# A change to a kernel

A Trainium2 kernel in Tile for eight cores. Each change is traced through the code before it is run; then its result is given, and at the end why.

## The inputs

From the reference program:

~~~python
D_MODEL = 1024
BATCH = 1
SEQ = 512
DEPTH = 1
HEAD_DIM = 64
A_HEADS = 4
A_VDIM = 2 * HEAD_DIM
B_HEADS = 8
B_KV_HEADS = 2
B_GROUP = B_HEADS // B_KV_HEADS
A_OUT = A_HEADS * A_VDIM
B_OUT = B_HEADS * HEAD_DIM
D_MIX = A_OUT + B_OUT
A_QK = A_HEADS * 2 * HEAD_DIM
B_Q = B_HEADS * HEAD_DIM
B_KV = B_KV_HEADS * HEAD_DIM
SPLITS = (A_QK, A_QK, A_OUT, B_Q, B_KV, B_KV)
D_IN_PROJ = sum(SPLITS)
Q_BLOCK = 128
GRID_W = 64
ROPE_THETA = 10000.0
EPS = 1e-6
N_EXPERTS = 32
TOP_K = 4
D_EXPERT = 1024
SWIGLU_LIMIT = 7.0
SWIGLU_ALPHA = 1.702
MOE_BLOCK = 256
kernel_name = "hymba_diffattn_axialgqa_moe_encoder"
_drawn_inputs = setup_float32
def setup_float32(seed: int = 0) -> dict:
    key = jax.random.key(0)
    ks = jax.random.split(key, 24)
    f = jnp.float32
    def nrm(k, shape, scale):
        return jax.random.normal(k, shape, f) * scale
    def gain(k, shape):
        return 1.0 + 0.02 * jax.random.normal(k, shape, f)
    L = DEPTH
    return {
        "x": jax.random.normal(ks[0], (BATCH, SEQ, D_MODEL), f),
        "norm1_g": gain(ks[1], (L, D_MODEL)),
        "w_in": nrm(ks[2], (L, D_MODEL, D_IN_PROJ), D_MODEL ** -0.5),
        "a_qnorm_g": gain(ks[3], (L, HEAD_DIM)),
        "a_knorm_g": gain(ks[4], (L, HEAD_DIM)),
        "a_lq1": nrm(ks[5], (L, HEAD_DIM), 0.1),
        "a_lk1": nrm(ks[6], (L, HEAD_DIM), 0.1),
        "a_lq2": nrm(ks[7], (L, HEAD_DIM), 0.1),
        "a_lk2": nrm(ks[8], (L, HEAD_DIM), 0.1),
        "a_subln_g": gain(ks[9], (L, A_VDIM)),
        "b_qnorm_g": gain(ks[10], (L, HEAD_DIM)),
        "b_knorm_g": gain(ks[11], (L, HEAD_DIM)),
        "w_out": nrm(ks[12], (L, D_MIX, D_MODEL), D_MIX ** -0.5),
        "norm2_g": gain(ks[13], (L, D_MODEL)),
        "router_w": nrm(ks[14], (L, D_MODEL, N_EXPERTS), D_MODEL ** -0.5),
        "router_b": nrm(ks[15], (L, N_EXPERTS), 0.01),
        "w_gate": nrm(ks[16], (L, N_EXPERTS, D_MODEL, D_EXPERT), D_MODEL ** -0.5),
        "b_gate": nrm(ks[17], (L, N_EXPERTS, D_EXPERT), 0.01),
        "w_up": nrm(ks[18], (L, N_EXPERTS, D_MODEL, D_EXPERT), D_MODEL ** -0.5),
        "b_up": nrm(ks[19], (L, N_EXPERTS, D_EXPERT), 0.01),
        "w_down": nrm(ks[20], (L, N_EXPERTS, D_EXPERT, D_MODEL), D_EXPERT ** -0.5),
        "b_down": nrm(ks[21], (L, N_EXPERTS, D_MODEL), 0.01),
    }
def setup_float32(seed=0):
    import zlib
    import numpy as np
    out = dict(_drawn_inputs(seed))
    spreads = {}
    factors = {'a_lq1': 98.944,
     'b_qnorm_g': 8.0,
     'b_knorm_g': 6.511,
     'b_gate': 8.0,
     'b_up': 23.065,
     'b_down': 8.0,
     'a_knorm_g': 3.071,
     'router_b': 2.729}
    for name, (base, spread) in spreads.items():
        noise = np.random.default_rng([zlib.crc32(name.encode()), seed]).standard_normal(out[name].shape)
        drawn = base * np.exp(spread * noise) if base else spread * noise
        out[name] = __import__('jax').numpy.asarray(drawn.astype(out[name].dtype))
    for name, factor in factors.items():
        out[name] = (out[name] * factor).astype(out[name].dtype)
    return out
def setup_inputs():
    return {k: jnp.asarray(v).astype(jnp.bfloat16) for k, v in setup_float32(0).items()}
~~~

## The kernel

This version passes the check below. Parts that the changes do not touch are left out, as marked.

~~~python
import math
import numpy as np
import concourse.bass as bass
import concourse.tile as tile
from concourse import mybir
F32 = mybir.dt.float32
I32 = mybir.dt.int32
F16 = mybir.dt.float16
BF16 = mybir.dt.bfloat16
ALU = mybir.AluOpType
ACTF = mybir.ActivationFunctionType
AX = mybir.AxisListType
E = mybir.EngineType
GROUPS = [list(range(8))]
CAP = 112
PACK = 256
NW = 16
EPS = 1e-6
# ... lines 19 to 24 left out
        "w_down": (None, ax, None, None),
        "b_gate": (None, ax, None),
        "b_up": (None, ax, None),
    }
def _tables():
    p = np.arange(128)
# ... lines 31 to 37 stand in the diff
    a1 = pos[:, :, None] * f1
    row, col = np.floor(pos / 64), pos % 64
    a2 = np.concatenate([row[:, :, None] * f2, col[:, :, None] * f2], -1)
    ang = np.stack([a1, a2], 2).astype(np.float32)
    rope = np.stack([np.cos(ang), np.sin(ang)], 1).reshape(128, 2 * 4 * 2 * 32)
    sel = np.zeros((128, 4, 64), np.float16)
    for t in range(4):
        sel[p, t, 4 * (p % 16) + t] = 1.0
    return c16, rope.astype(np.float32), sel.reshape(128, 256)
def kernel(tc, ins, outs):
    nc = tc.nc
    V, A, T, G, SP = nc.vector, nc.scalar, nc.tensor, nc.gpsimd, nc.sync
# ... lines 50 to 53 left out
    pid = nc.partition_id()
    x_in = ins["x"][0]
    out = outs[0][0]
    with (
        tc.sbuf_pool(name="w", bufs=NW) as wp,
        tc.sbuf_pool(name="const", bufs=1) as cp,
        tc.manual_schedule(engines={E.PE, E.Activation, E.DVE, E.SP, E.Pool}),
    ):
        pp_cm = tc.psum_pool(name="ps", bufs=8)
        psum = {"pool": pp_cm.__enter__()}
# ... lines 64 to 70 stand in the diff
        iota1 = c16[:, 256 : 256 + CAP]
        c32 = cp.tile([128, 256], F32, name="c32")
# ... lines 73 to 84 stand in the diff
        id16b = cp.tile([128, 128], BF16, name="id16b")
        xb = cp.tile([128, 512], F32, name="xb")
        g_all = cp.tile([128, 4, 32], F16, name="g_all")
        h2_all = cp.tile([128, 4, 2, 512], BF16, name="h2_all")
        order = []
        for what, e in (("gu", 0), ("gu", 1), ("d", 0), ("gu", 2), ("d", 1), ("d", 2), ("gu", 3), ("d", 3)):
            for b in range(2):
                if what == "gu":
                    order += [(n, e, b, (slice(2 * p, 2 * p + 2), slice(0, 512))) for n in ("w_gate", "w_up") for p in range(4)]
                else:
                    for c in range(2):
                        order += [("w_down", e, b, (slice(4 * p, 4 * p + 4), slice(256 * c, 256 * c + 256))) for p in range(2)]
        chunk = {}
        issued = []
        def after(d, i):
            tc.add_manual_dep(
                d.ins, i.ins.name, mybir.DependencyInfo(mybir.DependencyClass.Sync, mybir.DependencyReason.DATA), reason="pace",
            )
        def stream(n, gate=None):
            for _ in range(min(n, len(order) - len(issued))):
                name, e, half, (ks, ns) = order[len(issued)]
                if (name, e, half) not in chunk:
                    chunk[name, e, half] = wp.tile([128, 8, 512], BF16, tag="w", name="wchunk")
                t = chunk[name, e, half]
                src = ins[name][0, e].rearrange("(k p) n -> p k n", p=128)[:, :, half * 512 : half * 512 + 512]
                d = SP.dma_start(out=t[:, ks, ns], in_=src[:, ks, ns])
                if len(issued) >= DEPTH:
                    after(d, issued[-DEPTH])
                if gate is not None:
                    after(d, gate)
                    gate = None
                issued.append(d)
        tick = cp.tile([1, 8], F32, name="tick")
        def sent(i):
            return G.memset(tick[:, i : i + 1], 0.0)
        def warm(n):
            w = bank()
            for _ in range(n):
                T.matmul(w[:], lhsT=id16, rhs=wz[:], start=True, stop=True)
        A.preload_act_table_set("natural_log_exp_and_others")
        if True:
            ap_cm = tc.sbuf_pool(name="attn", bufs=1)
# ... lines 127 to 133 stand in the diff
            xv = x_in.rearrange("(p t) d -> p t d", t=4)
            A.dma_start(out=g1row[:], in_=ins["norm1_g"][0].rearrange("(k p) -> k p", p=128))
            SP.dma_start(out=c16[:], in_=c16_d[:])
            for t in range(4):
                SP.dma_start(out=x_sb[:, t, :], in_=xv[:, t, :])
            wv = ins["w_in"][0].rearrange("(k p) n -> p k n", p=128)
            o64 = pid * 64
            grp = (pid // 4) * 64
            hd2 = (pid // 2) * 128
            for c0, off, n in (
                (0, o64 + 512, 64),
                (64, grp + 2048, 64),
                (128, o64, 64),
                (192, o64 + 1536, 64),
                (256, hd2 + 1024, 128),
                (384, grp + 2176, 64),
            ):
                SP.dma_start(out=w_sb[:, :, c0 : c0 + n], in_=wv[:, :, bass.ds(off, n)])
            G.dma_start(out=rope[:], in_=rope_d[:].rearrange("p (a t v f) -> p a t v f", a=2, t=4, v=2))
# ... lines 153 to 177 stand in the diff
            T2 = ap_.tile([128, 2, 4, 2, 64], F32, name="T2")
            for i, sc in ((0, 1.0), (1, 0.125)):
                v2 = slice(2 * i, 2 * i + 2)
                G.tensor_scalar(out=gq[:, v2, :], in0=gain[:, v2, :], scalar1=sc, scalar2=0.0, op0=ALU.mult, op1=ALU.add)
                G.tensor_scalar(out=gs_[:, v2, 0:32], in0=gain[:, v2, 32:64], scalar1=-sc, scalar2=0.0, op0=ALU.mult, op1=ALU.add)
                G.tensor_scalar(out=gs_[:, v2, 32:64], in0=gain[:, v2, 0:32], scalar1=sc, scalar2=0.0, op0=ALU.mult, op1=ALU.add)
                for v in range(2):
                    for dst, gg, cs in ((T1, gq, 0), (T2, gs_, 1)):
                        G.tensor_tensor(
                            out=dst[:, i, :, v, :].rearrange("p t (h f) -> p t h f", h=2),
                            in0=gg[:, 2 * i + v, :].rearrange("p (h f) -> p h f", h=2).unsqueeze(1).to_broadcast([128, 4, 2, 32]),
                            in1=rope[:, cs, :, v, :].unsqueeze(2).to_broadcast([128, 4, 2, 32]),
# ... lines 190 to 195 stand in the diff
            w16 = ap_.tile([128, 8, 448], F16, name="w16")
            g1big = ap_.tile([128, 8, 128], BF16, name="g1big")
            qkT = ap_.tile([128, 2, 512], F16, name="qkT")
            va = ap_.tile([128, 4, 192], F16, name="va")
            xT = ap_.tile([128, 8, 512], BF16, name="xT")
            junk = ap_.tile([128, 1024], BF16, name="junk")
            ss1 = ap_.tile([128, 4], F32, name="ss1")
            rx = ap_.tile([128, 4], F32, name="rx")
            epsb = ap_.tile([128, 4], F32, name="epsb")
            V.tensor_copy(out=id16b[:], in_=id16)
            pcol = bank(BF16)
            T.transpose(pcol[:, 0:8], g1row[:], id16b[0:8, 0:8])
            A.copy(g1big[:], pcol[:, 0:8].unsqueeze(2).to_broadcast([128, 8, 128]))
            for t in range(4):
                pt = bank(BF16)
                for k in range(8):
                    T.transpose(pt[:, k * 128 : k * 128 + 128], x_sb[:, t, k * 128 : k * 128 + 128], id16b[:])
                dst, src = xT[:, :, t * 128 : t * 128 + 128], pt[:].rearrange("p (k n) -> p k n", k=8)
                V.tensor_copy(out=dst, in_=src)
                A.activation(junk[:], x_sb[:, t, :], ACTF.Square, accum_out=ss1[:, t : t + 1])
# ... lines 216 to 242 left out
            def rotate(i):
# ... lines 244 to 262 left out
                A.activation(s[:], s[:], ACTF.Exp, scale=-0.5)
                ra[i], s8[i] = a, s
            def finish_qk(i):
                qk16 = rp.tile([128, 4, 128], F16, name="qk16")
                V.tensor_tensor(
                    out=qk16[:].rearrange("p t (v f) -> p (t v) f", v=2),
                    in0=ra[i][:].rearrange("p (v f) -> p v f", v=8),
                    in1=s8[i][:].unsqueeze(2).to_broadcast([128, 8, 64]),
                    op=ALU.mult,
                )
                pt = bank(F16)
                for t in range(4):
                    T.transpose(pt[:, t * 128 : t * 128 + 128], qk16[:, t, :], id16)
                A.copy(qkT[:, i, :], pt[:, 0:512])
# ... lines 277 to 280 left out
            rotate(0)
            rotate(1)
            v_out(0, pv0)
            finish_qk(0)
            pv1 = v_proj(2)
            v_out(2, pv1)
# ... lines 287 to 295 stand in the diff
                cc.wait_inc(cc.sems[i], inc, acquire=[dst])
            units = [(t, br) for t in range(4) for br in range(2)]
            with tc.sbuf_pool(name="sm", bufs=4) as sp_:
                Ps, dens, PTs = {}, {}, {}
                for i in range(len(units) + 3):
                    if i < 8:
                        t, br = units[i]
                        b0 = br * 64
                        s_ps = bank()
                        T.matmul(s_ps[:], lhsT=qkT[b0 : b0 + 64, 1, t * 128 : t * 128 + 128], rhs=qkT[b0 : b0 + 64, 0, :], start=True, stop=True)
                        nm = sp_.tile([128, 1], F32, name="nm")
                        V.tensor_reduce(out=nm[:], in_=s_ps[:], axis=AX.X, op=ALU.max, negate=True)
                        P = sp_.tile([128, 512], F16, name="P")
                        den = sp_.tile([128, 1], F32, name="den")
                        A.activation(P[:], s_ps[:], ACTF.Exp, bias=nm[:], accum_out=den[:])
                        Ps[i], dens[i] = P, den
                    if 0 <= i - 2 < 8:
                        j = i - 2
                        pt = bank(F16)
                        for kt in range(4):
                            T.transpose(pt[:, kt * 128 : kt * 128 + 128], Ps[j][:, kt * 128 : kt * 128 + 128], id16)
                        PT = sp_.tile([128, 512], F16, name="PT")
                        V.tensor_copy(out=PT[:], in_=pt[:, 0:512])
                        V.reciprocal(out=dens[j][:], in_=dens[j][:])
                        PTs[j] = PT
                    if 0 <= i - 3 < 8:
                        j = i - 3
                        t, br = units[j]
                        c0, cn = (0, 128) if br == 0 else (128, 64)
# ... lines 325 to 332 stand in the diff
            ap_ = bp_cm.__enter__()
            pcol = bank(BF16)
            T.transpose(pcol[:, 0:73], rowp[0:73, :], id16b[0:73, 0:73])
# ... lines 336 to 433 stand in the diff
            pm_cm = tc.psum_pool(name="pm", bufs=2, reuse_waits="tile")
            psum["pool"] = pm_cm.__enter__()
            pa_cm = tc.psum_pool(name="pa", bufs=1, reuse_waits="tile")
            pa = pa_cm.__enter__()
# ... lines 438 to 454 stand in the diff
            for t in range(4):
                n = 4 - t
                T.matmul(
                    rk[:, 4 * (t + 1) : 20].rearrange("p (t e) -> p t e", e=4),
                    lhsT=ones16,
                    rhs=mask[:, t : t + 1, :].to_broadcast([128, n, 4]),
                    start=False, stop=t == 3, skip_group_check=True,
                )
            rank1 = mp.tile([128, 16], F32, name="rank1")
            rank16 = mp.tile([128, 16], F16, name="rank16")
# ... lines 465 to 476 stand in the diff
            G.memset(Sgp[:], 0.0)
            G.memset(yT[:], 0.0)
            tot = mp.tile([128, 4], F32, name="tot")
            V.tensor_copy(out=tot[:], in_=rk[:, 16:20])
            offf = mp.tile([128, 2], F32, name="offf")
            off_i = mp.tile([1, 2], I32, name="off_i")
            d2 = mp.tile([128, 1], F32, name="d2")
            G.tensor_scalar(out=offf[:], in0=tot[:, 0:2], scalar1=float(CAP), scalar2=0.0, op0=ALU.min, op1=ALU.add)
            G.tensor_tensor(out=offf[:, 1:2], in0=offf[:, 0:1], in1=offf[:, 1:2], op=ALU.add)
            G.tensor_copy(out=off_i[:], in_=offf[0:1, :])
            G.tensor_scalar(out=d2[:], in0=offf[:, 1:2], scalar1=float(CAP - PACK), scalar2=0.0, op0=ALU.add, op1=ALU.max)
            G.tensor_tensor(out=tot[:, 2:3], in0=tot[:, 2:3], in1=d2[:], op=ALU.add)
# ... lines 489 to 504 stand in the diff
            extra_i = mp.tile([1, 1], I32, name="extra_i")
            V.tensor_reduce(out=most[:], in_=tot[0:1, :], axis=AX.X, op=ALU.max)
            V.tensor_scalar(out=full[:], in0=iota1[0:1, 0:5], scalar1=float(CAP), scalar2=most[:], op0=ALU.mult, op1=ALU.is_lt)
            V.reduce_sum(out=extra[:], in_=full[:], axis=AX.X)
            V.tensor_copy(out=extra_i[:], in_=extra[:])
            xe = mp.tile([128, 8, 4, CAP], BF16, name="xe")
            for h in range(2):
                pg = gu
                for t, jj in [(t, jj) for t in range(4) for jj in range(4)] if h == 0 else [(t, jj) for jj in range(4) for t in range(4)]:
                    for e in range(4):
                        T.matmul(
                            pg[jj][:, e * CAP : e * CAP + CAP].shape_from_register(shp[e]),
                            lhsT=h2_all[:, t, h, jj * 128 : jj * 128 + 128],
                            rhs=S[:, t, e, :].shape_from_register(shp[e]),
                            start=t == 0 and e == 0, stop=t == 3 and e == 3, skip_group_check=True,
                        )
                for jj in range(4):
                    dst, src = xe[:, 4 * h + jj].rearrange("p e s -> p (e s)"), pg[jj][:, 0 : 4 * CAP]
                    g2 = colp[:, 64 + 4 * h + jj : 65 + 4 * h + jj]
                    if jj % 2:
                        A.activation(dst, src, ACTF.Copy, scale=g2)
                    else:
                        V.tensor_scalar(out=dst, in0=src, scalar1=g2, scalar2=None, op0=ALU.mult)
            ST = mp.tile([128, 3, 4, 128], F16, name="ST")
            mid = mp.tile([128, 4, 8, CAP], BF16, name="mid")
            n4 = 4 * CAP
            turn = [0]
            def next_pair():
                turn[0] ^= 2
                return gu[turn[0]], gu[turn[0] + 1]
# ... lines 535 to 538 left out
            def gate_up_mm(e, b, fill=False):
                pgate, pup = next_pair()
                for ps, w in ((pgate, wg[e, b]), (pup, wu[e, b])):
                    for k in range(8):
                        for j in range(4):
                            T.matmul(
# ... lines 545 to 552 left out
            def glu(e, b, pgate, pup):
                c0 = e * 8 + b * 4
# ... lines 555 to 557 left out
                def bias(c):
# ... lines 559 to 614 left out
            def down(n0, n, py, ks):
                w, c0 = wd[3, n0 // 512], n0 % 512
# ... lines 617 to 641 left out
            def finish(i, pc):
                n0, n = chunks[i]
                c0 = n0 % 256
# ... lines 645 to 649 left out
                for j in range(2):
# ... lines 651 to 655 left out
                    else:
                        A.copy(dst, src)
                send(cc, i, recv[i], part[i], rearrange="R (S a) t f -> S (R a) t f", sizes={"a": 16, "t": 4})
            def deliver(i):
                n0, n = chunks[i]
                h, c0 = n0 // 512, n0 % 512
                hs, cs = slice(64 * h, 64 * h + 64), slice(c0, c0 + n)
                pr = bank() if i < 2 else gu[(0, 0, p1, p1 + 1, p0)[i]]
                for t in range(4):
                    T.matmul(pr[hs, 0:n], lhsT=sel[:, 64 * t : 64 * t + 64], rhs=recv[i][:, t, :], start=t == 0, stop=t == 3)
                V.tensor_add(out=fin[hs, cs], in0=pr[hs, 0:n], in1=xb[hs, cs])
                q0 = c0 // 256 * 256
                quarter = fin_all[hs, 8 * q0 : 8 * q0 + 2048].rearrange("p (R f) -> p R f", R=8)
                send(cc, 5 + i, quarter[:, :, c0 - q0 : c0 - q0 + n], fin[hs, cs], repeat="R p f -> S p R f")
                if (n0 + n) % 256 == 0:
                    SP.dma_start(out=ov[:, :, n0 + n - 256 : n0 + n], in_=quarter)
            def again(e):
                e1 = bass.ds(e, 1)
                S0, Sg0 = S[:, :, 0, :], Sg3[:]
                xs, bg, bu, gb = y[0:CAP, 0, :], mid[0:CAP, 1].rearrange("p k s -> p (k s)")[:, 0:512], mid[0:CAP, 2].rearrange("p k s -> p (k s)")[:, 0:512], yT[0:CAP, 0:2, :].rearrange("p k s -> p (k s)")[:, 0:512]
# ... lines 676 to 682 stand in the diff
                    pt = bank(BF16)
                    for k in range(8):
                        T.transpose(pt[:, k * CAP : k * CAP + CAP], src[:, 128 * k : 128 * k + 128], id16b[0:CAP, 0:CAP])
                    V.tensor_copy(out=dst, in_=pt[:, 0 : 8 * CAP].rearrange("p (k s) -> p k s", k=8))
                for h in range(2):
                    for t in range(4):
                        T.matmul(spare_ps[h][0:CAP, :], lhsT=S[:, t, 0, :], rhs=h2_all[:, t, h, :], start=t == 0, stop=t == 3)
                    V.tensor_copy(out=xs[:, 512 * h : 512 * h + 512], in_=spare_ps[h][0:CAP, :])
                flip(xs, xe[:, :, 0, :])
                V.tensor_tensor(out=xe[:, :, 0, :], in0=xe[:, :, 0, :], in1=colp[:, 64:72].unsqueeze(2).to_broadcast([128, 8, CAP]), op=ALU.mult)
                for b in range(2):
                    load(0, "w_gate", b)
                    load(1, "w_up", b)
                    SP.dma_start(out=bg, in_=ins["b_gate"][0][e1, 512 * b : 512 * b + 512].rearrange("o n -> (o n)").partition_broadcast(CAP))
                    SP.dma_start(out=bu, in_=ins["b_up"][0][e1, 512 * b : 512 * b + 512].rearrange("o n -> (o n)").partition_broadcast(CAP))
                    for i in range(2):
                        for k in range(8):
                            T.matmul(spare_ps[i][0:CAP, :], lhsT=xe[:, k, 0, :], rhs=spare[i][:, k, :], start=k == 0, stop=k == 7)
                    V.tensor_tensor(out=gb, in0=spare_ps[0][0:CAP, :], in1=bg, op=ALU.add)
                    V.tensor_scalar(out=gb, in0=gb, scalar1=7.0, scalar2=None, op0=ALU.min)
                    A.activation(sg, gb, ACTF.Sigmoid, scale=1.702)
                    V.tensor_tensor(out=gb, in0=gb, in1=sg, op=ALU.mult)
                    V.tensor_tensor(out=ub, in0=spare_ps[1][0:CAP, :], in1=bu, op=ALU.add)
                    V.tensor_scalar(out=ub, in0=ub, scalar1=7.0, scalar2=-7.0, op0=ALU.min, op1=ALU.max)
                    V.scalar_tensor_tensor(out=xs[:, 512 * b : 512 * b + 512], in0=ub, scalar=1.0, in1=gb, op0=ALU.add, op1=ALU.mult)
                flip(xs, mid[:, 0])
                for b in range(2):
                    load(b, "w_down", b)
                    for k in range(8):
                        T.matmul(spare_ps[b][0:CAP, :], lhsT=mid[:, 0, k, :], rhs=spare[b][:, k, :], start=k == 0, stop=k == 7)
                    V.tensor_copy(out=xs[:, 512 * b : 512 * b + 512], in_=spare_ps[b][0:CAP, :])
                pst = bank(F16)
                for t in range(4):
                    T.transpose(pst[0:CAP, t * 128 : t * 128 + 128], Sg3[:, t, :], id16)
                V.tensor_copy(out=ST[0:CAP, 0].rearrange("p t m -> p (t m)"), in_=pst[0:CAP, 0:512])
                for q in range(3):
                    combine(spare_ps, 0, q, True, True, CAP)
                    for j in range(2):
                        V.tensor_add(out=half(q, j), in0=half(q, j), in1=spare_ps[j][:])
                combine(last, 0, 3, False, False, CAP)
            gate_up(0, 0)
            rounds = nc.values_load(extra_i[0:1, 0:1], min_val=0, max_val=5)
            gate_up(0, 1)
            off_a = offsets(A)
            gate_up(1, 0)
            down_t(0)
            gate_up(1, 1)
# ... lines 730 to 735 stand in the diff
            down_last(2)
            turn_back(0, [bank(BF16), bank(BF16)])
            turn_back(1, [t[:].bitcast(BF16) for t in gu[turn[0] ^ 2 : (turn[0] ^ 2) + 2]])
            early(0, [bank(), bank()])
            early(1, pair(pa))
            early(2, [bank(), bank()])
            last = pair(pa)
            for i in range(2):
                combine(last, i, 3, i == 0, False)
# ... lines 745 to 747 left out
            spare = [wp.tile([128, 8, 512], BF16, tag="w", name="spare") for _ in range(2)]
            spare_ps = gu[p0 : p0 + 2]
            with tc.If(rounds == 0, preferred_fallthrough_block=False) as few:
                pass
            with few.Else():
                r2 = rank16[:].rearrange("p (t e) -> p t e", e=4)[:, :, 2:3]
                V.tensor_scalar(out=r2, in0=r2, scalar1=d2[:], scalar2=None, op0=ALU.add)
                with tc.For_i(0, rounds, 1):
                    V.tensor_scalar(out=rank16[:], in0=rank16[:], scalar1=-float(CAP), scalar2=None, op0=ALU.add)
# ... lines 757 to 762 left out
            cc_cm = tc.collective(replica_groups=GROUPS, shared_outs=[recv_[:], fin_all[:]], sems=10)
            cc = cc_cm.__enter__()
# ... lines 765 to 774 left out
            every, first, second = range(8), range(4), range(4, 8)
# ... lines 776 to 800 left out
~~~

## The check

Each version is built for the chip and then run in the instruction-level simulator with its race detector on. The run must end, and the outputs must be finite and agree with the reference within bounds. A version can fail by a data race, a semaphore race, a deadlock, NaN or inf, wrong values, a read of memory that it has not written, or a refusal by the build. The simulator fills memory that was never written with NaN and refuses most reads of bytes that still belong to an earlier tile. Tile gives a tile its slot at its first write; tiles of one tag take their slots in the order in which the code first writes them, while other ready work may be reordered; a deadlock over slots is found when the kernel is built.

## Change 1, to the kernel above

~~~diff
--- before.py
+++ after.py
@@ -31,7 +31,8 @@
     ident = np.eye(128, dtype=np.float32)
     upper = (p[:, None] < p[None, :]).astype(np.float32)
     iota = np.broadcast_to(np.arange(1, CAP + 1, dtype=np.float32), (128, CAP))
-    c16 = np.concatenate([ident, upper, iota], axis=1).astype(np.float16)
+    blk = (p[:, None] // 16 == np.arange(8)[None, :]).astype(np.float32)
+    c16 = np.concatenate([ident, upper, iota, blk], axis=1).astype(np.float16)
     pos = (4 * p[:, None] + np.arange(4)[None, :]).astype(np.float32)
     f1 = (10000.0 ** (-(np.arange(0, 64, 2, dtype=np.float32) / 64))).astype(np.float32)
     f2 = (10000.0 ** (-(np.arange(0, 32, 2, dtype=np.float32) / 32))).astype(np.float32)
@@ -64,7 +65,7 @@
         def bank(dt=F32, n=None):
             n = n or (512 if dt == F32 else 1024)
             return psum["pool"].tile([128, n], dt, tag="bank", name="bank")
-        c16 = cp.tile([128, 256 + CAP], F16, name="c16")
+        c16 = cp.tile([128, 264 + CAP], F16, name="c16")
         id16, upper = c16[:, 0:128], c16[:, 128:256]
         ones_ = cp.tile([128, 128], F16, name="ones_")
         ones16 = ones_[:]
@@ -73,12 +74,12 @@
         id32, fold = c32[:, 0:128], c32[:, 128:256]
         rowp = cp.tile([74, 128], BF16, name="rowp")
         colp = cp.tile([128, 74], F32, name="colp")
-        rw = cp.tile([128, 8, 32], BF16, name="rw")
-        rw32 = cp.tile([128, 8, 32], F32, name="rw32")
+        rw = cp.tile([128, 4, 32], BF16, name="rw")
+        rw32 = cp.tile([128, 4, 32], F32, name="rw32")
         rb = cp.tile([128, 32], BF16, name="rb")
         xr = cp.tile([128, 512], BF16, name="xr")
         bd = cp.tile([32, 1024], BF16, name="bd")
-        lq = cp.tile([64, 4, 64], BF16, name="lq")
+        lq = cp.tile([128, 4, 64], BF16, name="lq")
         sel = cp.tile([128, 256], F16, name="sel")
         wz = cp.tile([128, 512], F16, name="wz")
         G.memset(wz[:], 0.0)
@@ -127,7 +128,7 @@
             ap_ = ap_cm.__enter__()
             x_sb = wp.tile([128, 4, 1024], BF16, tag="w", name="x_sb")
             w_sb = wp.tile([128, 8, 448], BF16, tag="w", name="w_sb")
-            wout = [wp.tile([128, 8, 512], BF16, tag="w", name="wout") for _ in range(2)]
+            wout = wp.tile([128, 8, 512], BF16, tag="w", name="wout")
             rope = ap_.tile([128, 2, 4, 2, 32], F32, name="rope")
             gain = ap_.tile([128, 4, 64], BF16, name="gain")
             g1row = ap_.tile([8, 128], BF16, name="g1row")
@@ -153,25 +154,22 @@
             for i, n in enumerate(("a_knorm_g", "b_knorm_g", "a_qnorm_g", "b_qnorm_g")):
                 G.dma_start(out=gain[:, i, :], in_=ins[n][0].partition_broadcast(128))
             wov = ins["w_out"][0].rearrange("(k p) n -> p k n", p=128)
-            for h in range(2):
-                SP.dma_start(out=wout[h][:], in_=wov[:, :, 512 * h : 512 * h + 512])
-            xrv = x_in[bass.ds(o64, 64), :]
+            half_d = pid % 2
+            SP.dma_start(out=wout[:], in_=wov[:, :, bass.ds(half_d * 512, 512)])
             small = [
                 (rowp[72:73, :], ins["a_subln_g"][:]),
                 (rowp[64:72, :], ins["norm2_g"][0].rearrange("(k p) -> k p", p=128)),
                 (rowp[0:32, :], ins["b_gate"][0].rearrange("e (j p) -> (e j) p", p=128)),
                 (rowp[32:64, :], ins["b_up"][0].rearrange("e (j p) -> (e j) p", p=128)),
             ]
-            small += [(lq[:, i, :], ins[n][0].partition_broadcast(64)) for i, n in enumerate(("a_lq1", "a_lq2", "a_lk1", "a_lk2"))]
-            small += [(rw[:], ins["router_w"][0].rearrange("(k p) n -> p k n", p=128))]
-            for h in range(2):
-                small.append((xr[64 * h : 64 * h + 64, :], xrv[:, 512 * h : 512 * h + 512]))
+            small += [(lq[:, i, :], ins[n][0].partition_broadcast(128)) for i, n in enumerate(("a_lq1", "a_lq2", "a_lk1", "a_lk2"))]
+            small += [(rw[:], ins["router_w"][0][bass.ds(half_d * 512, 512), :].rearrange("(k p) n -> p k n", p=128))]
             small += [(rb[:], ins["router_b"][0].partition_broadcast(128)), (bd[:], ins["b_down"][0]), (sel[:], sel_d[:])]
             for i, (dst, src) in enumerate(small):
                 SP.dma_start(out=dst, in_=src)
                 if i % 2:
                     stream(1)
-            stream(9)
+            stream(13)
             gq = ap_.tile([128, 4, 64], F32, name="gq")
             gs_ = ap_.tile([128, 4, 64], F32, name="gs_")
             T1 = ap_.tile([128, 2, 4, 2, 64], F32, name="T1")
@@ -190,6 +188,7 @@
                             op=ALU.mult,
                         )
             G.memset(ones_[:], 1.0)
+            G.tensor_copy(out=xr[:], in_=x_sb[:].rearrange("p t d -> p (t d)")[:, bass.ds(pid * 512, 512)])
             G.tensor_copy(out=id32, in_=id16)
             for h in range(2):
                 G.tensor_tensor(out=fold[:, 64 * h : 64 * h + 64], in0=id16[:, 0:64], in1=id16[:, 64:128], op=ALU.add)
@@ -287,9 +286,10 @@
             finish_qk(1)
             warm(4)
             rp_cm.__exit__(None, None, None)
-            o_send = cp.tile([128, 4, 192], F16, name="o_send")
-            o_recv = cp.tile([64, 8, 192], F16, name="o_recv")
-            cc_cm = tc.collective(replica_groups=GROUPS, shared_outs=[o_recv[:], h2_all[:], g_all[:]], sems=4)
+            lg_all = cp.tile([128, 4, 2, 33], F32, name="lg_all")
+            o_send = cp.tile([128, 4, 2, 192], F16, name="o_send")
+            o_recv = cp.tile([128, 8, 192], F16, name="o_recv")
+            cc_cm = tc.collective(replica_groups=GROUPS, shared_outs=[o_recv[:], h2_all[:], lg_all[:]], sems=4)
             cc = cc_cm.__enter__()
             def send(cc, i, dst, src, **pattern):
                 inc = cc.remote_dma_broadcast_einops(dst, src, remote_sem=cc.sems[i], **pattern)
@@ -325,8 +325,8 @@
                         o_ps = bank()
                         for kt in range(4):
                             T.matmul(o_ps[:, 0:cn], lhsT=PTs[j][:, kt * 128 : kt * 128 + 128], rhs=va[:, kt, c0 : c0 + cn], start=kt == 0, stop=kt == 3)
-                        A.activation(o_send[:, t, c0 : c0 + cn], o_ps[:, 0:cn], ACTF.Copy, scale=dens[j][:])
-            send(cc, 0, o_recv[:], o_send[:], rearrange="R (S a) t f -> S (a t) R f")
+                        A.activation(o_send[:, t, :, c0 : c0 + cn], o_ps[:, 0:cn].unsqueeze(1).to_broadcast([128, 2, cn]), ACTF.Copy, scale=dens[j][:])
+            send(cc, 0, o_recv[:], o_send[:].rearrange("p t h f -> p (t h) f"), rearrange="R p S f -> S p R f")
             stream(11, sent(0))
             ap_cm.__exit__(None, None, None)
             bp_cm = tc.sbuf_pool(name="rows", bufs=1, reuse_waits="tile")
@@ -336,98 +336,69 @@
             A.copy(colp[:, 0:73], pcol[:, 0:73])
             V.tensor_scalar(out=colp[:, 32:64], in0=colp[:, 32:64], scalar1=1.0, scalar2=None, op0=ALU.add)
             subg = colp[:, 72:73]
-            lp = cp.tile([64, 2, 64], F32, name="lp")
-            ls = cp.tile([64, 2], F32, name="ls")
-            neglam = cp.tile([64, 1], F32, name="neglam")
+            lp = cp.tile([128, 2, 64], F32, name="lp")
+            ls = cp.tile([128, 2], F32, name="ls")
+            neglam = cp.tile([128, 1], F32, name="neglam")
             V.tensor_tensor(out=lp[:], in0=lq[:, 0:2, :], in1=lq[:, 2:4, :], op=ALU.mult)
             V.reduce_sum(out=ls[:], in_=lp[:], axis=AX.X)
             A.activation(ls[:], ls[:], ACTF.Exp)
             V.tensor_sub(out=neglam[:], in0=ls[:, 1:2], in1=ls[:, 0:1])
             V.tensor_scalar(out=neglam[:], in0=neglam[:], scalar1=-0.2, scalar2=None, op0=ALU.add)
-            V.tensor_tensor(out=rw32[:], in0=rw[:], in1=colp[:, 64:72].unsqueeze(2).to_broadcast([128, 8, 32]), op=ALU.mult)
+            V.tensor_tensor(out=rw32[:], in0=rw[:], in1=colp[:, bass.ds(64 + half_d * 4, 4)].unsqueeze(2).to_broadcast([128, 4, 32]), op=ALU.mult)
             warm(12)
             junk = ap_.tile([128, 512], BF16, name="junk2")
-            od = ap_.tile([64, 4, 128], F32, name="od")
-            oc = ap_.tile([64, 4, 128], F16, name="oc")
-            sso = ap_.tile([64, 4], F32, name="sso")
+            od = ap_.tile([128, 4, 128], F32, name="od")
+            oc = ap_.tile([128, 4, 128], F16, name="oc")
+            sso = ap_.tile([128, 4], F32, name="sso")
             orv = o_recv[:].rearrange("p (h c) f -> p h c f", c=2)
             V.scalar_tensor_tensor(out=od[:], in0=orv[:, :, 1, 0:128], scalar=neglam[:], in1=orv[:, :, 0, 0:128], op0=ALU.mult, op1=ALU.add)
-            ob = ap_.tile([64, 8, 64], F16, name="ob")
+            ob = ap_.tile([128, 8, 64], F16, name="ob")
             A.copy(ob[:], o_recv[:, :, 128:192])
             for j in range(2):
-                A.activation(junk[0:64, j * 128 : j * 128 + 128], od[:, j, :], ACTF.Square, accum_out=sso[:, j : j + 1])
-                V.scalar_tensor_tensor(out=junk[0:64, 256 + j * 128 : 384 + j * 128], in0=od[:, 2 + j, :], scalar=1.0, in1=od[:, 2 + j, :], op0=ALU.mult, op1=ALU.mult, accum_out=sso[:, 2 + j : 3 + j])
+                A.activation(junk[:, j * 128 : j * 128 + 128], od[:, j, :], ACTF.Square, accum_out=sso[:, j : j + 1])
+                V.scalar_tensor_tensor(out=junk[:, 256 + j * 128 : 384 + j * 128], in0=od[:, 2 + j, :], scalar=1.0, in1=od[:, 2 + j, :], op0=ALU.mult, op1=ALU.mult, accum_out=sso[:, 2 + j : 3 + j])
             A.activation(sso[:], sso[:], ACTF.Ln, scale=1.0 / 128, bias=EPS)
             A.activation(sso[:], sso[:], ACTF.Exp, scale=-0.5, bias=math.log(0.8))
-            oT = ap_.tile([128, 8, 64], F16, name="oT")
+            oT = ap_.tile([128, 8, 128], F16, name="oT")
             ptt = bank(F16)
             for j in range(4):
-                T.transpose(ptt[:, j * 64 : 64 + j * 64], ob[:, 2 * j : 2 * j + 2, :].rearrange("p a f -> p (a f)"), id16[0:64, 0:64])
-            V.tensor_copy(out=oT[:, 4:8, :], in_=ptt[:, 0:256].rearrange("p (j n) -> p j n", j=4))
-            V.tensor_tensor(out=oc[:], in0=od[:], in1=sso[:].unsqueeze(2).to_broadcast([64, 4, 128]), op=ALU.mult)
+                T.transpose(ptt[:, j * 128 : 128 + j * 128], ob[:, 2 * j : 2 * j + 2, :].rearrange("p a f -> p (a f)"), id16)
+            V.tensor_copy(out=oT[:, 4:8, :], in_=ptt[:, 0:512].rearrange("p (j n) -> p j n", j=4))
+            V.tensor_tensor(out=oc[:], in0=od[:], in1=sso[:].unsqueeze(2).to_broadcast([128, 4, 128]), op=ALU.mult)
             y_ps = bank()
             def out_proj(j, first, last):
-                for h in range(2):
-                    T.matmul(y_ps[64 * h : 64 * h + 64, :], lhsT=oT[:, j, :], rhs=wout[h][:, j, :], start=first, stop=last)
+                T.matmul(y_ps[:], lhsT=oT[:, j, :], rhs=wout[:, j, :], start=first, stop=last)
             for j in range(4, 8):
                 out_proj(j, j == 4, False)
             ptt = bank(F16)
             for j in range(4):
-                T.transpose(ptt[:, j * 64 : j * 64 + 64], oc[:, j, :], id16[0:64, 0:64])
-            V.tensor_scalar(out=oT[:, 0:4, :], in0=ptt[:, 0:256].rearrange("p (j n) -> p j n", j=4), scalar1=subg, scalar2=None, op0=ALU.mult)
+                T.transpose(ptt[:, j * 128 : j * 128 + 128], oc[:, j, :], id16)
+            V.tensor_scalar(out=oT[:, 0:4, :], in0=ptt[:, 0:512].rearrange("p (j n) -> p j n", j=4), scalar1=subg, scalar2=None, op0=ALU.mult)
             for j in range(4):
                 out_proj(j, False, j == 3)
-            x1 = cp.tile([128, 512], F32, name="x1")
-            xT1 = ap_.tile([128, 4, 2, 64], F32, name="xT1")
+            x1 = ap_.tile([128, 512], F32, name="x1")
+            x1b = ap_.tile([128, 512], BF16, name="x1b")
+            lgm = ap_.tile([128, 33], F32, name="lgm")
+            xT1 = ap_.tile([128, 4, 128], F32, name="xT1")
+            h2v = h2_all[:].rearrange("p t h f -> p (t h) f")
             for q in range(2):
                 qs = slice(256 * q, 256 * q + 256)
                 V.tensor_add(out=x1[:, qs], in0=y_ps[:, qs], in1=xr[:, qs])
+                A.copy(x1b[:, qs], x1[:, qs])
+                send(cc, 1 + q, h2v[:, :, qs], x1b[:, qs], repeat="R p f -> S p R f")
             for q in range(2):
                 pxt = bank()
                 for j in range(2):
                     T.transpose(pxt[:, j * 128 : j * 128 + 128], x1[:, 256 * q + j * 128 : 256 * q + j * 128 + 128], id32)
-                V.tensor_copy(out=xT1[:, 2 * q : 2 * q + 2], in_=pxt[:, 0:256].rearrange("p (j h r) -> p j h r", j=2, h=2))
-            ss2 = ap_.tile([128, 1], F32, name="ss2")
-            A.activation(junk[:], x1[:], ACTF.Square, accum_out=ss2[:])
-            f_ps = bank()
-            T.matmul(f_ps[:, 0:1], lhsT=fold, rhs=ss2[:], start=True, stop=True)
-            r2 = ap_.tile([128, 1], F32, name="r2")
-            A.activation(r2[:], f_ps[:, 0:1], ACTF.Ln, scale=1.0 / 1024, bias=EPS)
-            A.activation(r2[:], r2[:], ACTF.Exp, scale=-0.5)
-            h2s = ap_.tile([128, 512], BF16, name="h2s")
+                V.tensor_copy(out=xT1[:, 2 * q : 2 * q + 2], in_=pxt[:, 0:256].rearrange("p (j r) -> p j r", j=2))
+            A.activation(junk[:], x1[:], ACTF.Square, accum_out=lgm[:, 32:33])
             l_ps = bank()
-            for q, j, h in [(q, j, h) for q in range(2) for j in (2 * q, 2 * q + 1) for h in range(2)]:
-                for o in range(2):
-                    T.matmul(l_ps[64 * o : 64 * o + 64, 0:32], lhsT=xT1[:, j, h], rhs=rw32[:, 4 * h + j, :], start=j == 0 and h == 0, stop=j == 3 and h == 1)
-            V.tensor_scalar(out=h2s[:], in0=x1[:], scalar1=r2[:], scalar2=None, op0=ALU.mult)
-            for h in range(2):
-                send(cc, 1 + h, h2_all[:, :, h, :], h2s[64 * h : 64 * h + 64, :], repeat="R (a t) f -> S (R a) t f", sizes={"a": 16, "t": 4})
-            lg = ap_.tile([128, 32], F32, name="lg")
-            V.scalar_tensor_tensor(out=lg[:], in0=l_ps[:, 0:32], scalar=r2[:], in1=rb[:], op0=ALU.mult, op1=ALU.add)
-            top = ap_.tile([128, 8], F32, name="top")
-            V.max(out=top[:], in_=lg[:])
-            ntop = ap_.tile([128, 1], F32, name="ntop")
-            V.tensor_scalar(out=ntop[:], in0=top[:, 0:1], scalar1=-1.0, scalar2=None, op0=ALU.mult)
-            ex = ap_.tile([128, 32], F32, name="ex")
-            A.activation(ex[:], lg[:], ACTF.Exp, bias=ntop[:])
-            A.preload_act_table_set("sigmoid_and_others")
-            em = ap_.tile([128, 32], F32, name="em")
-            gsum = ap_.tile([128, 1], F32, name="gsum")
-            V.scalar_tensor_tensor(out=em[:], in0=lg[:], scalar=top[:, 3:4], in1=ex[:], op0=ALU.is_ge, op1=ALU.mult, accum_out=gsum[:])
-            V.reciprocal(out=gsum[:], in_=gsum[:])
-            gt = ap_.tile([128, 32], F16, name="gt")
-            V.tensor_scalar(out=gt[:], in0=em[:], scalar1=gsum[:], scalar2=None, op0=ALU.mult)
-            send(cc, 3, g_all[:], gt[0:64, :], repeat="R (a t) f -> S (R a) t f", sizes={"a": 16, "t": 4})
+            for j in range(4):
+                T.matmul(l_ps[:, 0:32], lhsT=xT1[:, j], rhs=rw32[:, j, :], start=j == 0, stop=j == 3)
+            V.tensor_copy(out=lgm[:, 0:32], in_=l_ps[:, 0:32])
+            send(cc, 3, lg_all[:].rearrange("p t h f -> p (t h) f"), lgm[:], repeat="R p f -> S p R f")
             cc_cm.__exit__(None, None, None)
             stream(8, sent(1))
-            pgt = bank(F16)
-            T.transpose(pgt[0:32, 0:64], gt[0:64, :], id16[0:64, 0:64])
-            gT = ap_.tile([32, 64], F16, name="gT")
-            V.tensor_copy(out=gT[:], in_=pgt[0:32, 0:64])
-            pbd = bank()
-            for h in range(2):
-                T.matmul(pbd[64 * h : 64 * h + 64, :], lhsT=gT[:], rhs=bd[:, 512 * h : 512 * h + 512], start=True, stop=True)
-            V.tensor_add(out=xb[:], in0=pbd[:], in1=x1[:])
             bp_cm.__exit__(None, None, None)
         pp_cm.__exit__(None, None, None)
         with tc.sbuf_pool(name="moe", bufs=1, reuse_waits="tile") as mp, tc.sbuf_pool(name="moe2", bufs=2, reuse_waits="tile") as mp2:
@@ -438,17 +409,30 @@
             gu_cm = tc.psum_pool(name="gu", bufs=1, reuse_waits="tile")
             gu_ = gu_cm.__enter__()
             gu = [gu_.tile([128, 512], F32, name="gu%d" % i) for i in range(4)]
-            for t in gu:
-                V.memset(t[:], 0.0)
+            for i, t in enumerate(gu):
+                if i % 2:
+                    A.copy(t[:], wz[:])
+                else:
+                    V.memset(t[:], 0.0)
             warm(7)
-            gsel = mp.tile([128, 4, 4], F16, name="gsel")
-            V.tensor_copy(out=gsel[:], in_=g_all[:, :, bass.ds(pid * 4, 4)])
+            mine = bass.ds(pid * 4, 4)
+            lgs = mp.tile([128, 4, 33], F32, name="lgs")
+            lg = mp.tile([128, 4, 32], F32, name="lg")
+            r2 = mp.tile([128, 4], F32, name="r2")
+            top = mp.tile([128, 4, 8], F32, name="top")
+            V.tensor_tensor(out=lgs[:], in0=lg_all[:, :, 0, :], in1=lg_all[:, :, 1, :], op=ALU.add)
+            A.activation(r2[:], lgs[:, :, 32], ACTF.Ln, scale=1.0 / 1024, bias=EPS)
+            A.activation(r2[:], r2[:], ACTF.Exp, scale=-0.5)
+            V.tensor_tensor(out=lg[:], in0=lgs[:, :, 0:32], in1=r2[:].unsqueeze(2).to_broadcast([128, 4, 32]), op=ALU.mult)
+            V.tensor_tensor(out=lg[:], in0=lg[:], in1=rb[:].unsqueeze(1).to_broadcast([128, 4, 32]), op=ALU.add)
+            for t in range(4):
+                V.max(out=top[:, t, :], in_=lg[:, t, :])
             stream(len(order))
             wg = {k[1:]: v for k, v in chunk.items() if k[0] == "w_gate"}
             wu = {k[1:]: v for k, v in chunk.items() if k[0] == "w_up"}
             wd = {k[1:]: v for k, v in chunk.items() if k[0] == "w_down"}
             mask = mp.tile([128, 4, 4], F16, name="mask")
-            V.tensor_scalar(out=mask[:], in0=gsel[:], scalar1=0.0, scalar2=None, op0=ALU.is_gt)
+            V.tensor_tensor(out=mask[:], in0=lg[:, :, mine], in1=top[:, :, 3:4].to_broadcast([128, 4, 4]), op=ALU.is_ge)
             rk = bank()
             mv = mask[:].rearrange("p t e -> p (t e)")
             T.matmul(rk[:, 0:16], lhsT=upper, rhs=mv, start=True, stop=False, skip_group_check=True)
@@ -465,12 +449,27 @@
             gself = mp.tile([128, 16], F32, name="gself")
             cnt = mp.tile([1, 4], I32, name="cnt")
             V.tensor_scalar(out=cnt[:], in0=rk[0:1, 16:20], scalar1=1.0, scalar2=float(CAP), op0=ALU.max, op1=ALU.min)
-            V.scalar_tensor_tensor(out=rank16[:], in0=rk[:, 0:16], scalar=1.0, in1=mv, op0=ALU.add, op1=ALU.mult)
+            V.scalar_tensor_tensor(out=rank1[:], in0=rk[:, 0:16], scalar=1.0, in1=mv, op0=ALU.add, op1=ALU.mult)
             shp = [T.shape_register(e) for e in range(4)]
             T.move_shape(shp, [[(1, T.value_load(cnt[0:1, e : e + 1], min_val=1, max_val=CAP))] for e in range(4)])
-            A.copy(rank1[:], rank16[:])
-            A.copy(gself[:], gsel[:].rearrange("p t e -> p (t e)"))
-            S = mp.tile([128, 4, 4, CAP], BF16, name="S")
+            S = mp.tile([128, 4, 4, CAP], F16, name="S")
+            for t in range(4):
+                for e in range(4):
+                    c = 4 * t + e
+                    V.tensor_scalar(out=S[:, t, e, :], in0=iota1, scalar1=rank1[:, c : c + 1], scalar2=r2[:, t : t + 1], op0=ALU.is_equal, op1=ALU.mult)
+            ex = mp.tile([128, 4, 32], F32, name="ex")
+            em = mp.tile([128, 4, 32], F32, name="em")
+            gsum = mp.tile([128, 4], F32, name="gsum")
+            V.tensor_tensor(out=ex[:], in0=lg[:], in1=top[:, :, 0:1].to_broadcast([128, 4, 32]), op=ALU.subtract)
+            A.activation(ex[:], ex[:], ACTF.Exp)
+            A.preload_act_table_set("sigmoid_and_others")
+            V.tensor_tensor(out=em[:], in0=lg[:], in1=top[:, :, 3:4].to_broadcast([128, 4, 32]), op=ALU.is_ge)
+            V.tensor_tensor(out=em[:], in0=em[:], in1=ex[:], op=ALU.mult)
+            V.reduce_sum(out=gsum[:], in_=em[:], axis=AX.X)
+            V.reciprocal(out=gsum[:], in_=gsum[:])
+            V.tensor_tensor(out=g_all[:], in0=em[:], in1=gsum[:].unsqueeze(2).to_broadcast([128, 4, 32]), op=ALU.mult)
+            V.tensor_copy(out=gself[:].rearrange("p (t e) -> p t e", e=4), in_=g_all[:, :, mine])
+            V.tensor_copy(out=rank16[:], in_=rank1[:])
             Sgp = mp.tile([128, 4, 3 * CAP], F16, name="Sgp")
             Sg3 = mp.tile([128, 4, CAP], F16, name="Sg3")
             yT = mp.tile([128, 8, 3 * CAP], BF16, name="yT")
@@ -489,16 +488,28 @@
             def offsets(eng):
                 return [0] + [eng.value_load(off_i[0:1, i : i + 1], min_val=0, max_val=(i + 1) * CAP) for i in range(2)]
             off_g = offsets(G)
-            for t in range(4):
-                V.tensor_tensor(
-                    out=S[:, t], in0=iota1.unsqueeze(1).to_broadcast([128, 4, CAP]),
-                    in1=rank16[:, 4 * t : 4 * t + 4].unsqueeze(2).to_broadcast([128, 4, CAP]), op=ALU.is_equal,
-                )
             for e in range(4):
                 for t in range(4):
                     c = 4 * t + e
                     dst = Sgp[:, t, bass.ds(off_g[e], CAP)] if e < 3 else Sg3[:, t, :]
                     G.tensor_scalar(out=dst, in0=iota1, scalar1=rank1[:, c : c + 1], scalar2=gself[:, c : c + 1], op0=ALU.is_equal, op1=ALU.mult)
+            selo = mp.tile([128, 256], F16, name="selo")
+            blk1 = mp.tile([128, 1], F32, name="blk1")
+            G.tensor_copy(out=blk1[:], in_=c16[:, bass.ds(pid + 256 + CAP, 1)])
+            G.tensor_scalar(out=selo[:], in0=sel[:], scalar1=blk1[:], scalar2=0.0, op0=ALU.mult, op1=ALU.add)
+            def residual():
+                pgt = bank()
+                for t in range(4):
+                    T.matmul(pgt[0:32, 0:64], lhsT=g_all[:, t, :], rhs=selo[:, 64 * t : 64 * t + 64], start=t == 0, stop=t == 3)
+                gT = mp.tile([32, 64], F16, name="gT")
+                V.tensor_copy(out=gT[:], in_=pgt[0:32, 0:64])
+                pbd = bank()
+                for h in range(2):
+                    hs = slice(64 * h, 64 * h + 64)
+                    for t in range(4):
+                        T.matmul(pbd[hs, :], lhsT=selo[:, 64 * t : 64 * t + 64], rhs=h2_all[:, t, h, :], start=t == 0, stop=False)
+                    T.matmul(pbd[hs, :], lhsT=gT[:], rhs=bd[:, 512 * h : 512 * h + 512], start=False, stop=True)
+                A.copy(xb[:], pbd[:])
             most = mp.tile([1, 1], F32, name="most")
             full = mp.tile([1, 5], F32, name="full")
             extra = mp.tile([1, 1], F32, name="extra")
@@ -676,7 +687,8 @@
                 sg, ub = y[0:CAP, 1, 0:512], y[0:CAP, 1, 512:1024]
                 r4 = rank16[:].rearrange("p (t e) -> p t e", e=4)[:, :, e1]
                 V.tensor_tensor(out=S0, in0=iota1.unsqueeze(1).to_broadcast([128, 4, CAP]), in1=r4.to_broadcast([128, 4, CAP]), op=ALU.is_equal)
-                V.tensor_tensor(out=Sg0, in0=S0, in1=gsel[:, :, e1].to_broadcast([128, 4, CAP]), op=ALU.mult)
+                V.tensor_tensor(out=Sg0, in0=S0, in1=g_all[:, :, bass.ds(pid * 4 + e, 1)].to_broadcast([128, 4, CAP]), op=ALU.mult)
+                V.tensor_tensor(out=S0, in0=S0, in1=r2[:].unsqueeze(2).to_broadcast([128, 4, CAP]), op=ALU.mult)
                 def load(i, name, b):
                     SP.dma_start(out=spare[i][:], in_=ins[name][0][e1, :, 512 * b : 512 * b + 512].rearrange("o (k p) n -> p (o k) n", p=128))
                 def flip(src, dst):
@@ -730,6 +742,7 @@
             back(0)
             gate_up(2, 0)
             back(1)
+            residual()
             down_t(1)
             gate_up(2, 1)
             back(2)
~~~

### Trace

1. Hunks in order.
 - `_tables` appends `blk` (8 columns) to `c16`; its tile becomes 376 columns.
 - `rw` and `rw32` shrink to 4 k-blocks; `lq` grows to 128 partitions.
 - `wout` becomes one tile of tag "w" instead of two.
 - Loads: half of `w_out` and of `router_w` by `half_d = pid % 2`; `xrv` loads go; `stream(9)` becomes `stream(13)`.
 - Pool copies `xr` out of `x_sb`.
 - `lg_all` is new, `o_send` gains an h dimension, `o_recv` becomes 128 partitions; `cc` still has 4 semaphores.
 - The rows section works on 128 tokens × 512 columns, sends raw `x1b` (sems 1, 2) and partial logits plus a sum of squares (sem 3).
 - MoE: softmax and top-4 run on every core over all tokens; `r2` [128,4] is folded into `S`, now F16; `residual()` builds `xb`; `again` reads `g_all` and `r2`.

2. Constants. Columns are 128 + 128 + 112 + 8 = 376, the tile is 264 + 112 = 376. `c16[:, bass.ds(pid + 256 + CAP, 1)]` reads columns 368 to 375, inside `blk`. The declaration of `c16_d` is left out.

3. Does the smaller count of "w" tiles upset the slots? `small` has 4 + 4 + 1 + 3 = 12 entries, so 6 pieces, then 13 make 19 pieces or 5 tiles (4 pieces each). `stream(11)` gives 30, `stream(8)` 38, 10 tiles. With `x_sb`, `w_sb`, `wout` that is 13 of 16 slots. Of 24 chunk tiles, 13 take free slots, 3 follow the three input tiles, and the last 8 (`d2`, `gu3`, `d3`) follow the 8 tiles that are used first: the four of `gu0`, the two of `gate_up(1, 0)` and the two of `d0`. No piece needed by an early gate_up stands behind a slot it must free itself. Closed.

4. Does the token layout agree? `o_send` viewed as `p (t h) f` has index S = 2t + h, so core S gets tile t = S // 2, tokens 4p + t, and columns by h = S % 2. `xr` starts at `pid * 512` in `p (t d)`: t·1024 + h·512, e.g. core 0 at 0, core 3 at 1536, core 7 at 3584 (ending at 4096, the edge). `wout` takes columns `half_d * 512`. The row `R = 2t + h` of `h2v` fits `h2_all[:, t, h, :]`. All agree.

5. `xr` on Pool reads SBUF and writes SBUF, BF16 both; `x_sb` is loaded by the four SP transfers, and Tile orders both that read and the later reuse of the slot.

6. Does every wait survive in the collective? `send` issues and then calls `cc.wait_inc(cc.sems[i], inc, acquire=[dst])`. Indices are 0, 1, 2, 3, each once, against `sems=4`. Sems 1 and 2 acquire disjoint column halves of `h2v`; sem 3 acquires `lg_all`. Sources and destinations match in dtype (BF16/BF16, F32/F32), so no cast. `lg_all` has its first read, `lgs`, after the acquire.

7. Output projection: `oT` is [128,8,128]; four F16 transposes use 512 of 1024 columns of a bank. `y_ps` starts at j = 4 and stops at j = 3 over 8 matmuls, one group in the bank. The old code already mixed F16 `oT` with BF16 `wout`.

8. Logits. `rw[:, k]` holds rows 512·half + 128k + p; the gain is column 64 + 4·half + k. `xT1[:, j]` holds the matching columns. `lgm[:, 32]` sums 512 squares, and the pair sum divided by 1024 gives the mean. Ln and Exp stand before the sigmoid preload, and the only ACT work placed between is a copy, which the Trainium skill's page on ScalarE puts in every set. All cores use the same `lg_all`, so the masks agree.

9. PSUM preset: `A.copy(t[:], wz[:])` writes F32 zeros into `gu1` and `gu3`, a 4-byte dtype as PSUM requires; `wz` was memset. Different tiles are different banks, so VectorE and ScalarE do not meet.

10. `S` by `tensor_scalar`: both pointer scalars are F32, so they share one dtype, as the Trainium skill's VectorE page demands of a pair. `S` holds r2 at the matching slot; `pg` then holds r2·x1, and `g2` follows. `rank1` is written by VectorE before `S`, and `rank16` is copied from it. No order gap.

11. `residual()`: `selo` keeps partitions 16·pid to 16·pid+15, row 4(p % 16) + t. `pbd` opens two groups in rows 0–63 and 64–127, different quadrants, so by the skill's PSUM page the second `start` does not clear the first. The last matmul adds `gT`·`bd`. `xb` is written before `deliver` reads it. `h2_all` in BF16 serves as residual, a rounding only.

12. `again` is a nested function, so it resolves `r2` when called. Which `r2` is bound then? The MoE section binds `r2 = mp.tile([128, 4], F32, name="r2")`. But the unchanged overflow code runs first in `few.Else()`: `r2 = rank16[:].rearrange("p (t e) -> p t e", e=4)[:, :, 2:3]`, in the same `kernel` scope. Before the change `again` never read `r2`, so this rebinding was harmless.

13. Followed further: in the loop, `again` meets `V.tensor_tensor(out=S0, in0=S0, in1=r2[:].unsqueeze(2).to_broadcast([128, 4, CAP]), op=ALU.mult)`. `r2` is now a view of shape [128,4,1]; `unsqueeze(2)` makes [128,4,1,1], four dimensions, asked to broadcast to three. The call of `again` is in the left-out lines 757 to 762, but the body is traced whatever `rounds` is at run time, since `If` and `For_i` are runtime constructs. Four dimensions have no meaning as a broadcast to three, and the builder would be expected to stop there.

14. If the builder instead dropped the extra dimension, `S0` would be multiplied by ranks in place of the norm. That would be wrong values only when `rounds` is above zero, i.e. when an expert overflows `CAP` = 112; the average load is 512·4/32 = 64, so the branch may never run and the fault may stay hidden.

15. Space: visible growth in `mp` is about 2.8 KB, in `cp` about zero (`lg_all` and `o_send` add what `x1`, `rw`, `rw32` give back). The total cannot be formed.

16. Weighing: layout, semaphores, slots and PSUM close. The one fault is the captured name `r2`, met while tracing the overflow loop on every schedule. The forecast is a refusal at build from the four-dimension broadcast; a silent pass is possible only if the builder tolerates the mismatch and no expert overflows.

Verdict before the run: the build refuses it (chance of passing: 21 in 100).

### Result

The version was refused by the build.

~~~text
AssertionError: this matmul with shape_from_register operands is refused. Verified on hardware, with 128 partitions in rhs and in out at tile_position (0, 0): bf16 without a perf_mode; fp8 DoubleRow / DoubleRowSwInterleave without is_transpose. Got perf_mode=None, rhs dtype float16, 128 partitions in rhs and 128 in out at (0, 0), is_transpose=false on TRN2
~~~

## Trying a fix

The message refuses a matmul whose operands use `shape_from_register`. Its rhs is float16, with `perf_mode=None` and 128 partitions in both rhs and out; without a perf_mode only bf16 is admitted. The printed one is the gather into `pg[jj]`, whose rhs is `S[:, t, e, :].shape_from_register(shp[e])`. The change set this off by declaring `S` as F16 instead of BF16. A repair that keeps the register shapes without a perf_mode must give that rhs BF16; declaring `S` BF16 again does so and keeps the folded norm. `again` also reads `S`, as a plain lhsT, which BF16 suits as before. The fault of steps 12 and 13 is mended too: `few.Else()` rebinds `r2` before `again` reads it. A second name bound to the norm tile, `norm2r`, keeps it reachable there.

~~~diff
--- before.py
+++ after.py
@@ -419,5 +419,5 @@
             lgs = mp.tile([128, 4, 33], F32, name="lgs")
             lg = mp.tile([128, 4, 32], F32, name="lg")
-            r2 = mp.tile([128, 4], F32, name="r2")
+            norm2r = r2 = mp.tile([128, 4], F32, name="r2")
             top = mp.tile([128, 4, 8], F32, name="top")
             V.tensor_tensor(out=lgs[:], in0=lg_all[:, :, 0, :], in1=lg_all[:, :, 1, :], op=ALU.add)
@@ -453,5 +453,5 @@
             shp = [T.shape_register(e) for e in range(4)]
             T.move_shape(shp, [[(1, T.value_load(cnt[0:1, e : e + 1], min_val=1, max_val=CAP))] for e in range(4)])
-            S = mp.tile([128, 4, 4, CAP], F16, name="S")
+            S = mp.tile([128, 4, 4, CAP], BF16, name="S")
             for t in range(4):
                 for e in range(4):
@@ -689,5 +689,5 @@
                 V.tensor_tensor(out=S0, in0=iota1.unsqueeze(1).to_broadcast([128, 4, CAP]), in1=r4.to_broadcast([128, 4, CAP]), op=ALU.is_equal)
                 V.tensor_tensor(out=Sg0, in0=S0, in1=g_all[:, :, bass.ds(pid * 4 + e, 1)].to_broadcast([128, 4, CAP]), op=ALU.mult)
-                V.tensor_tensor(out=S0, in0=S0, in1=r2[:].unsqueeze(2).to_broadcast([128, 4, CAP]), op=ALU.mult)
+                V.tensor_tensor(out=S0, in0=S0, in1=norm2r[:].unsqueeze(2).to_broadcast([128, 4, CAP]), op=ALU.mult)
                 def load(i, name, b):
                     SP.dma_start(out=spare[i][:], in_=ins[name][0][e1, :, 512 * b : 512 * b + 512].rearrange("o (k p) n -> p (o k) n", p=128))
~~~

With `S` in BF16 the gather meets the admitted case, and `norm2r` gives `again` a [128, 4] tile that broadcasts to three dimensions. Both element types take 2 bytes, so the space total stays. The norm in `S` is now rounded to BF16, a relative error near 0.002 to 0.004, on top of the rounded `h2_all`; it should stay within the bounds. The refusal came before the overflow loop and `residual()` were built, so a hidden fault there is the larger risk. Chance of passing: 66 in 100.

The patched version passed the check.

The run confirms that the F16 `S` caused the refusal and that the mended lines pass; the patched version was not run on a chip. The patch cures the fault for the check, giving up only the finer F16 rounding of the norm in `S`. No run tested `norm2r` alone, so that hunk is not proven. That `again` reads `r2` after `few.Else()` rebinds it rests on its left-out call. Renaming the rebound view was another place.

## Why change 1 failed

Without a perf_mode, a matmul with register-shaped operands is verified in bf16; the rule comes from the message. Before the change `S` held zeros and ones in BF16, which was that form. The dtype alone left it. What `S` holds plays no part, so the folded norm may stay once it is rounded to BF16.

On a chip. The build refuses this version, so no program exists and nothing reaches a chip.

The trace in hindsight. Outcome reached by a wrong cause: steps 12 and 13 decided it on the name `r2`, while the build stopped at the float16 `rhs`. Step 16, "The one fault is the captured name `r2`", is false: the F16 `S` in the gather is a fault too, and the one reported. Step 10 checked the scalars' dtypes, not the dtype the register-shaped matmul accepts.

Step 8, "the only ACT work placed between is a copy", is false: the ScalarE instruction printed between r2's Exp and the sigmoid preload is the Exp on `ex`. Step 14's "i.e. when an expert overflows `CAP` = 112" is too narrow: `tot[:, 2:3]` gains `d2` before `most` is taken, so counts of 80, 80 and 100 give d2 = 16, a total of 116 and one round with no expert above 112.

The rebinding of `r2` is visible in the code, but no run built `again` with it. Step 13's refusal stays a guess, and the call is left out. The patched version avoids the question, since its `S0` line reads `norm2r`.

To carry over. When a change alters the dtype of a tile, follow it to every matmul that reads it. One with `shape_from_register` operands is accepted without a perf_mode in bf16, as the message says, so float16 there is refused.
